# A change to a kernel

A Trainium2 kernel in Tile. Each change is traced through the code before it is run; then its result is given, and at the end why.

## The inputs

From the reference program:

~~~python
D_MODEL = 2048
BATCH = 1
SEQ = 256
DEPTH = 2
DEC_BATCH = 8
DEC_SEQ = 4
PAST_LEN = 2048
PAGE_SIZE = 128
N_MIXERS = 2
N_CONV_LAYERS = (DEPTH + 1) // 2
N_SSM_LAYERS = DEPTH // 2
N_META = 16
D_CONV = D_MODEL
CONV_WIDTH = 3
SSM_GROUP_WIDTH = 16
SSM_GROUPS = D_MODEL // SSM_GROUP_WIDTH
SSM_STATE = 64
D_FF = 4 * D_MODEL
NORM_EPS = 1e-6
kernel_name = "hybrid_shortconv_s5_decoder_step"
~~~

The reference program's inputs, by name, type and shape:

~~~text
x_prompt: float32 [1, 256, 2048]
x_sample: float32 [8, 4, 2048]
state_conv: float32 [1, 8, 2, 2048]
state_ssm_re: float32 [1, 8, 128, 64]
state_ssm_im: float32 [1, 8, 128, 64]
meta_tokens: float32 [16, 2048]
norm_mixer: float32 [2, 2048]
norm_mlp: float32 [2, 2048]
norm_final: float32 [2048]
conv_w_in: float32 [1, 2048, 6144]
conv_w: float32 [1, 3, 2048]
conv_w_out: float32 [1, 2048, 2048]
ssm_lambda_re: float32 [1, 128, 64]
ssm_lambda_im: float32 [1, 128, 64]
ssm_log_step: float32 [1, 128]
ssm_b_re: float32 [1, 128, 64, 16]
ssm_b_im: float32 [1, 128, 64, 16]
ssm_c_re: float32 [1, 128, 16, 64]
ssm_c_im: float32 [1, 128, 16, 64]
ssm_d: float32 [1, 2048]
ssm_glu_w_a: float32 [1, 2048, 2048]
ssm_glu_w_b: float32 [1, 2048, 2048]
mlp_w_up: float32 [2, 2048, 8192]
mlp_w_down: float32 [2, 8192, 2048]
~~~

## The kernel

This version passes the check below. Parts that the changes do not touch are left out, as marked.

~~~python
import math
from contextlib import ExitStack
import concourse.bass as bass
import concourse.tile as tile
from concourse import mybir
from concourse.masks import make_identity
F32 = mybir.dt.float32
F32R = mybir.dt.float32r
I32 = mybir.dt.int32
AF = mybir.ActivationFunctionType
ALU = mybir.AluOpType
PSUM = bass.MemoryType.PSUM
DRAM = bass.MemoryType.DRAM
P = 128
D = 2048
DFF = 8192
NT = D // P
NK = 76
NP = 68
NS = 8
NM = 4
NL = NK - NM
N0 = 4 * NK
N1 = 4 * NL
EPS = 1e-6
LOOK = 2
NRAW = 4
# ... lines 28 to 33 stand in the diff
        self.raw, self.split = {}, {}
        self.idx = 0
        self.ndma = 0
        self.nprep = 0
    def dma_to(self, n):
        while self.ndma < min(n, len(self.slots)):
            r = self.pool.tile([P, 2, 512], F32, tag="raw", name="raw", bufs=NRAW)
            self.nc.sync.dma_start(out=r, in_=self.slots[self.ndma][0])
            self.raw[self.ndma] = r
            self.ndma += 1
    def prep_to(self, n):
        while self.nprep < min(n, len(self.slots)):
            i = self.nprep
            self.dma_to(i + 1)
            r = self.raw.pop(i)
            hi = self.pool.tile([P, 2, 512], F32R, tag="whi", name="whi", bufs=3)
            lo = self.pool.tile([P, 2, 512], F32R, tag="wlo", name="wlo", bufs=3)
            self.nc.scalar.activation(out=hi, in_=r, func=AF.Copy)
            eng = self.nc.gpsimd if self.slots[i][1] == "pool" else self.nc.vector
            eng.tensor_tensor(out=lo, in0=r, in1=hi.bitcast(F32), op=ALU.subtract)
            self.split[i] = (hi, lo)
            self.nprep += 1
    def take(self):
        i = self.idx
        self.prep_to(i + LOOK + 1)
        self.dma_to(i + LOOK + 1 + NRAW)
        self.idx += 1
        return self.split.pop(i)
def build(ctx, tc, I, O, dbg=None):
    nc = tc.nc
    V, S, G, T = nc.vector, nc.scalar, nc.gpsimd, nc.tensor
    cp = ctx.enter_context(tc.tile_pool(name="cp", bufs=1))
    wp = ctx.enter_context(tc.tile_pool(name="wp", bufs=1))
    rp = ctx.enter_context(tc.tile_pool(name="rp", bufs=1))
    tp = ctx.enter_context(tc.tile_pool(name="tp", bufs=2))
    pp = ctx.enter_context(tc.tile_pool(name="pp", bufs=1, space=PSUM))
    dp = ctx.enter_context(tc.tile_pool(name="dp", bufs=1, space=DRAM))
    ctx.enter_context(tc.manual_schedule())
    def psum():
        return pp.tile([P, 512], F32, tag="ps", name="ps", bufs=7)
    def psum1():
        return pp.tile([P, 512], F32, tag="px", name="px", bufs=1)
    slots = []
    def wslot(w, k0, c0, eng="dve"):
        slots.append((w[k0 * P:(k0 + 2) * P, c0:c0 + 512].rearrange("(t p) c -> p t c", p=P), eng))
    def wgroup(w, kts, c0, eng="dve"):
        for k0 in range(kts[0], kts[-1] + 1, 2):
            wslot(w, k0, c0, eng)
    KALL = list(range(NT))
    K1 = list(range(PARTS[0]))
    K2 = list(range(PARTS[0], NT))
    def wmlp(l):
        up, down = I["mlp_w_up"][l], I["mlp_w_down"][l]
        for f in range(9):
            if f < 8:
                for mg in range(2):
                    wgroup(up, KALL, f * 1024 + mg * 512)
            if f > 0:
                for mg in range(4):
                    wgroup(down, list(range((f - 1) * 8, f * 8)), mg * 512)
    w_in = I["conv_w_in"][0]
    for mg in range(4):
        for off in (D, 2 * D, 0):
            wgroup(w_in, KALL, off + mg * 512)
    for mg in range(4):
        wgroup(I["conv_w_out"][0], KALL, mg * 512)
    wmlp(0)
    glu = [(n, mg) for mg in range(4) for n in ("ssm_glu_w_b", "ssm_glu_w_a")]
# ... lines 102 to 108 stand in the diff
    W = WeightStream(nc, wp, slots)
    tasks = []
    bg = []
    heavy = [True]
    def later(fn, delay=1, front=False):
        if front:
            i = 0
            while i < len(tasks) and tasks[i][2]:
                i += 1
            tasks.insert(i, (W.idx + delay, fn, True))
        else:
            tasks.append((W.idx + delay, fn, False))
    pend = []
    def run_pend():
        p = pend[:]
        pend.clear()
        for f in reversed(p):
            f()
    def pop_tasks(n):
        run_pend()
        if tasks and tasks[0][2] and tasks[0][0] <= W.idx:
            tasks.pop(0)[1]()
            if heavy[0]:
                return
        k = 0
        i = 0
        while i < len(tasks) and k < n:
            if not tasks[i][2] and tasks[i][0] <= W.idx:
                tasks.pop(i)[1]()
                k += 1
            else:
                i += 1
    def flush():
        while tasks or pend:
            run_pend()
            if tasks:
                tasks.pop(0)[1]()
    def group(kts, rhs, n, rate=1, fast=False):
        ps = [psum() for _ in range(4)]
        def mm(m, kk, si, hi, lo):
            xh, xl = rhs(kts[si + kk])
            o = ps[m][:, :n]
            wh, wl = hi[:, kk, m * P:(m + 1) * P], lo[:, kk, m * P:(m + 1) * P]
            T.matmul(out=o, lhsT=wh, rhs=xh, start=si == 0 and kk == 0, stop=False)
            T.matmul(out=o, lhsT=wh, rhs=xl, start=False, stop=False)
            T.matmul(out=o, lhsT=wl, rhs=xh, start=False, stop=si + 2 >= len(kts) and kk == 1)
        for si in range(0, len(kts), 2):
            while si == 0 and len(tasks) > 3 and tasks[3][2]:
                tasks.pop(0)[1]()
            run_pend()
            hi, lo = W.take()
            if si + 2 >= len(kts):
                order = [(m, kk) for m in range(4) for kk in range(2)]
            else:
                order = [(m, kk) for kk in range(2) for m in range(4 if si else 3)]
                if si == 0:
                    order += [(3, 0), (3, 1)]
            for m, kk in order[:4]:
                mm(m, kk, si, hi, lo)
            pop_tasks(rate)
            for m, kk in order[4:]:
                mm(m, kk, si, hi, lo)
            if len(tasks) > 5 or fast:
                pop_tasks(rate)
            else:
                run_pend()
            if bg:
                f = bg[0]
                if hasattr(f, "__next__"):
                    if next(f, bg) is bg:
                        bg.pop(0)
                else:
                    bg.pop(0)
                    if f is not None:
                        it = f()
                        if hasattr(it, "__next__"):
                            bg.insert(0, it)
        return ps
# ... lines 187 to 190 left out
    h = cp.tile([P, NT, N0], F32, name="h")
# ... lines 192 to 202 left out
    wps = psum1()
    for _ in range(4):
        T.matmul(out=wps[:, :P], lhsT=ones, rhs=ones, start=True, stop=True)
    wc = tp.tile([P, 1], F32, tag="warm", name="wc")
    S.activation(out=wc, in_=one1, func=AF.Sqrt)
    xin = rp.tile([P, 2 * 8 * N0], F32, tag="HID", name="xin", bufs=2)
    xin2 = rp.tile([P, 2 * 8 * N0], F32, tag="HID", name="xin2", bufs=2)
    xc = [xin[:, 0:4096].rearrange("p (j c) -> p j c", j=4), xin2[:, 0:4096].rearrange("p (j c) -> p j c", j=4)]
    big = rp.tile([P, 12000], F32, tag="BIG", name="big")
    vyr = rp.tile([P, 2112], F32, tag="VYR", name="vyr")
    past = big[:, 6400:6656].rearrange("p (t r) -> p t r", t=NT)
    ncv = big[:, 6656:6944].rearrange("p (t r) -> p t r", t=NT)
    meta = I["meta_tokens"].rearrange("(k j) d -> k j d", j=4)
    xpr = I["x_prompt"][0].rearrange("(k j) d -> k j d", j=4)
    xsm = I["x_sample"]
# ... lines 218 to 222 left out
    S.dma_start(out=xc[0][0:NM, :, 0:256], in_=meta[:, :, 0:256])
    S.dma_start(out=xc[0][NP:NK, :, 0:256], in_=xsm[:, :, 0:256])
    nc.sync.dma_start(out=prow[0:32], in_=I["norm_mixer"].rearrange("l (t p) -> (l t) p", p=P))
    W.dma_to(1)
    load_xp(256, 256)
    load_xp(512, 512)
    W.dma_to(2)
    load_xp(1024, 512)
    W.dma_to(3)
    load_xp(1536, 512)
    W.dma_to(NRAW)
    for hf in range(2):
        c0 = 256 if hf == 0 else 0
        cs = slice(hf * 1024 + c0, hf * 1024 + 1024)
        G.dma_start(out=xc[hf][0:NM, :, c0:], in_=meta[:, :, cs])
        G.dma_start(out=xc[hf][NP:NK, :, c0:], in_=xsm[:, :, cs])
    G.dma_start(out=prow2[0:32], in_=I["norm_mlp"].rearrange("l (t p) -> (l t) p", p=P))
    G.dma_start(out=prow2[32:48], in_=I["norm_final"].rearrange("(t p) -> t p", p=P))
    G.dma_start(out=prow2[48:96], in_=I["conv_w"][0].rearrange("w (t p) -> (w t) p", p=P))
    scv = big[:16, 4096:4096 + D]
    for b in range(2):
        G.dma_start(out=scv[b * NS:(b + 1) * NS, :], in_=I["state_conv"][0][:, b, :])
# ... lines 245 to 257 stand in the diff
        def add():
            (eng if eng is not None and t < 10 else V).tensor_tensor(out=acc[:, :n], in0=acc[:, :n], in1=sq[:, :n], op=ALU.add)
        if eng is None:
            pend.append(add)
        else:
            add()
    def scale_hi(x, t, n, base):
        S.activation(out=cols(x[:, 0, t, :n], n), in_=cols(h[:, t, :], n), func=AF.Copy, scale=pcol(base, t))
    def scale_lo(x, t, n, base):
        V.scalar_tensor_tensor(out=cols(x[:, 1, t, :n], n), in0=cols(h[:, t, :], n), scalar=pcol(base, t),
                               in1=cols(x[:, 0, t, :n], n).bitcast(F32), op0=ALU.mult, op1=ALU.subtract)
    def norm_tile(x, t, n, base, eng=None):
        square_acc(t, n, eng)
        scale_hi(x, t, n, base)
        pend.append(lambda: scale_lo(x, t, n, base))
    def rsqrt_from(ps, s, y, out, then=None):
        V.tensor_scalar(out=s, in0=ps, scalar1=1.0 / D, scalar2=EPS, op0=ALU.mult, op1=ALU.add)
        S.activation(out=out, in_=s, func=AF.Sqrt)
        def rest():
# ... lines 277 to 282 left out
        pend.append(rest)
    def make_rstd(n, then=None):
        ps = psum1()
        T.matmul(out=ps[:, :n], lhsT=ones, rhs=acc[:, :n], start=True, stop=True)
        s = tp.tile([P, N0], F32, tag="sq", name="ns")
        y = tp.tile([P, N0], F32, tag="sq", name="ny")
        rsqrt_from(ps[:, :n], s[:, :n], y[:, :n], rstd[:, :n], then)
    xs = rp.tile([P, 2, NT, N0], F32R, tag="XS", name="xs")
    def params():
        ps = psum1()
        T.transpose(out=ps[:, :32], in_=prow[:32], identity=ident[:32, :32])
        V.tensor_copy(out=pv[:, :32], in_=ps[:, :32])
    def params2():
        ps = psum1()
        T.transpose(out=ps[:, :96], in_=prow2[:96], identity=ident[:96, :96])
        pend.append(lambda: V.tensor_copy(out=pv[:, 32:], in_=ps[:, :96]))
    def load_x(t, ps):
        for j in range(4):
            T.transpose(out=ps[:, j * NK:(j + 1) * NK],
                        in_=xc[t // 8][:NK, j, (t % 8) * P:(t % 8 + 1) * P], identity=ident[:NK, :NK])
        return ps
    def load_cp(t, ps):
        V.tensor_copy(out=h[:, t, :], in_=ps[:, :N0])
        scale_hi(xs, t, N0, MIX)
    def load_tile(t):
        ps = load_x(t, psum1())
        def cp():
            load_cp(t, ps)
            pend.append(lambda: scale_lo(xs, t, N0, MIX))
        pend.append(cp)
# ... lines 313 to 315 left out
    for t in range(1, 4):
        p8.append(load_x(t, psum()))
        load_cp(t, p8[t])
        if t == 1:
            W.prep_to(1)
        scale_lo(xs, t - 1, N0, MIX)
    scale_lo(xs, 3, N0, MIX)
    W.prep_to(2)
    for t in range(4, 8):
        p8.append(load_x(t, psum()))
    W.prep_to(3)
    load_cp(4, p8[4])
    def lo_of(*ts):
        pend.append(lambda: [scale_lo(xs, t, N0, MIX) for t in ts])
    def squares(t, n):
        for u in range(t, t + n):
            square_acc(u, N0, G, False)
    later(lambda: (load_cp(5, p8[5]), lo_of(4, 5)))
    later(lambda: (load_cp(6, p8[6]), load_cp(7, p8[7]), lo_of(6, 7)))
    for t in range(8, NT):
        later(lambda t=t: (load_tile(t), squares(t - 8, 2) if t % 2 == 0 else None))
    for t in range(8, NT, 2):
        later(lambda t=t: squares(t, 2))
    def load_past():
        ps = psum1()
        for t in range(NT):
            T.transpose(out=ps[:, t * 16:(t + 1) * 16], in_=scv[:, t * P:(t + 1) * P], identity=ident[:16, :16])
        pend.append(lambda: V.tensor_copy(out=past, in_=ps[:, :256].rearrange("p (t r) -> p t r", t=NT)))
# ... lines 344 to 347 left out
    d_m1 = dp.tile([NT, 2, 64, 4, 2, 64], F32, name="d_m1")
    d_m2 = dp.tile([NT, 2, 64, 4, 2, 64], F32, name="d_m2")
    d_t = dp.tile([4, 16, P, 4, 16], F32, name="d_t")
    def prep_tasks():
# ... lines 352 to 357 left out
        TWO_PI_C = 2 * math.pi - TWO_PI_A - TWO_PI_B
# ... lines 359 to 361 left out
        def t_alloc():
            st["vy"] = rp.tile([P, 2112], F32, tag="VYR", name="nat")
            st["big"] = rp.tile([P, 12000], F32, tag="BIG", name="prep")
            bg_ = st["big"]
            G.dma_start(out=nat(0), in_=I["ssm_lambda_re"][0])
            G.dma_start(out=nat(1), in_=I["ssm_lambda_im"][0])
            G.dma_start(out=nat(2, 1), in_=I["ssm_log_step"].rearrange("o g -> g o"))
            G.dma_start(out=nat(30, 16), in_=I["ssm_d"][0].rearrange("(g c) -> g c", c=16))
            G.dma_start(out=nat(31, 16), in_=I["norm_mixer"][1].rearrange("(g c) -> g c", c=16))
# ... lines 371 to 463 left out
        def t_w(ri, tau):
# ... lines 465 to 467 left out
            wb = bg_[:, 3072:7168].rearrange("g (p t c) -> g p t c", t=4, c=16)
# ... lines 469 to 473 left out
        def t_wm(ri, tau):
            bg_ = st["big"]
            wb = bg_[:, 3072:7168].rearrange("g (p t c) -> g p t c", t=4, c=16)
# ... lines 477 to 486 left out
        for ri in range(2):
# ... lines 488 to 529 left out
        for ri in range(2):
# ... lines 531 to 553 left out
        def t_kmm(c, part):
# ... lines 555 to 559 left out
            g0 = c * 16 + part * 8
# ... lines 561 to 590 left out
    def split(src, dh, dl):
        S.activation(out=dh, in_=src, func=AF.Copy)
        pend.append(lambda: V.tensor_tensor(out=dl, in0=src, in1=dh.bitcast(F32), op=ALU.subtract))
    def ev_c(t, i, ps):
        if t < 4:
            S.activation(out=ct[i], in_=ps[:, :N0], func=AF.Copy)
        else:
            V.tensor_tensor(out=ct[i], in0=ps[:, :N0], in1=rstd2, op=ALU.mult)
    def ev_h(t, i, ps):
        v = vx[i]
        vn = v[:, 2:6, :].rearrange("p b k -> p (b k)")
        V.tensor_tensor(out=vn, in0=ps[:, :N0], in1=ct[i], op=ALU.mult)
        if t < 4:
            V.tensor_tensor(out=vn, in0=vn, in1=rstd2, op=ALU.mult)
        G.tensor_copy(out=v[:, 0:2, 1:NP], in_=v[:, 4:6, 0:NP - 1])
        G.memset(v[:, 0:2, 0:1], 0.0)
        G.tensor_copy(out=v[:, 0:2, NP:NK], in_=past[:, t, :].rearrange("p (b s) -> p b s", b=2))
        G.tensor_copy(out=ncv[:, t, :].rearrange("p (b k) -> p b k", b=2), in_=v[:, 4:6, NP - 1:NK])
    def taps(t, i):
        v = vx[i].rearrange("p b k -> p (b k)")
        c = ct[i]
        S.activation(out=c, in_=v[:, 0:N0], func=AF.Copy, scale=pcol(CONV, t))
        def rest():
            for w in (1, 2):
                V.scalar_tensor_tensor(out=c, in0=v[:, w * NK:w * NK + N0], scalar=pcol(CONV + 16 * w, t), in1=c,
                                       op0=ALU.mult, op1=ALU.add)
            V.tensor_tensor(out=c, in0=c, in1=rstd, op=ALU.mult)
        pend.append(rest)
    def ev_b(t, i, ps):
        c1 = tp.tile([P, N0], F32, tag="ea", name="c1")
        V.tensor_tensor(out=c1, in0=ps[:, :N0], in1=ct[i], op=ALU.mult)
        zt = z[t // 8]
        split(c1, zt[:, 0, t % 8, :], zt[:, 1, t % 8, :])
    for mg in range(4):
        for part in range(3):
            if mg == 0 and part == 0:
                later(rstd_conv, 7)
            ps = group(KALL, rhs_of(xs), N0, fast=mg == 0 and part == 0)
            if mg % 2 == 0 and part == 2:
                z[mg // 2] = rp.tile([P, 2, 8, N0], F32R, tag="HID", name="z", bufs=2)
            for i in range(4):
                t = mg * 4 + i
                if part == 0:
                    later(lambda t=t, i=i, p=ps[i]: ev_c(t, i, p), front=True)
                    if mg == 0 and i == 3:
                        later(params2)
                        later(load_past)
                elif part == 1:
                    later(lambda t=t, i=i, p=ps[i]: ev_h(t, i, p), front=True)
                    later(lambda t=t, i=i: taps(t, i), 2 + i)
                else:
                    later(lambda t=t, i=i, p=ps[i]: ev_b(t, i, p), front=True)
    def h_add(t, ps, n):
        hv = cols(h[:, t, :], n)
        V.tensor_tensor(out=hv, in0=hv, in1=cols(ps[:, :n], n), op=ALU.add)
    cvt = [None]
    def conv_state_out(c):
        if c == 0:
            cvt[0] = rp.tile([P, 2112], F32, tag="VYR", name="cvt")
        cv = cvt[0]
        ps = psum1()
        for t in range(4):
            T.transpose(out=ps[:18, t * P:(t + 1) * P], in_=ncv[:, c * 4 + t, :], identity=ident)
        def ev():
            S.activation(out=cv[:18, c * 512:(c + 1) * 512], in_=ps[:18, :512], func=AF.Copy)
# ... lines 656 to 659 left out
        pend.append(ev)
    xs_mlp = rp.tile([P, 2, NT, N0], F32R, tag="XS", name="xs_m0")
# ... lines 662 to 664 left out
    for mg in range(4):
        ps = group(KALL, rhs_hid(z), N0)
        for i in range(4):
            later(lambda t=mg * 4 + i, p=ps[i]: ev_out(xs_mlp, t, p, N0, MLP), front=True)
        if mg == 0:
            for c in range(4):
                later(lambda c=c: conv_state_out(c))
    if dbg and dbg.get("stage") == 1:
        flush()
        nc.sync.dma_start(out=dbg["h"], in_=h)
        return
    def ev_up(hb, i, ps, n):
        zt = tp.tile([P, N0], F32, tag="ea", name="zt")
        V.tensor_tensor(out=zt[:, :n], in0=ps[:, :n], in1=rstd[:, :n], op=ALU.mult)
        at = tp.tile([P, N0], F32, tag="eb", name="at")
        V.scalar_tensor_tensor(out=at[:, :n], in0=zt[:, :n], scalar=0.0, in1=zt[:, :n], op0=ALU.max, op1=ALU.mult)
        split(at[:, :n], hb[:, 0, i, :n], hb[:, 1, i, :n])
    def mlp(x, n, base, last_ev):
        later(lambda: make_rstd(n), 5)
        hb = [None] * 8
        for f in range(9):
            if f < 8:
                hb[f] = rp.tile([P, 2, 8, N0], F32R, tag="HID", name="hid", bufs=2)
                for mg in range(2):
                    ps = group(KALL, lambda kt: (x()[:, 0, kt, :n], x()[:, 1, kt, :n]), n)
                    for i in range(4):
                        later(lambda b=hb[f], k=mg * 4 + i, p=ps[i]: ev_up(b, k, p, n), front=True)
            if f > 0:
                b = hb[f - 1]
                for mg in range(4):
                    ps = group(range(8), lambda kt: (b[:, 0, kt, :n], b[:, 1, kt, :n]), n)
                    for i in range(4):
                        t = mg * 4 + i
                        later(lambda t=t, p=ps[i]: h_add(t, p, n), front=True)
                    if f == 8:
                        for i in range(4):
# ... lines 701 to 707 stand in the diff
        vy = rp.tile([P, 2112], F32, tag="VYR", name="vy")
        ssm["vy"] = [vy[:NK, i * 512:(i + 1) * 512] for i in range(4)]
        ssm["nvy"] = 0
        b = rp.tile([P, 12000], F32, tag="BIG", name="ssm_big")
        nq = [p * 4 for p in PARTS]
        o1 = 64 * NK
        ssm["SH"] = [xr[:, o1:o1 + 85 * 2 * nq[0]].rearrange("p (s r q) -> p s r q", s=85, r=2),
                     b[:, 0:85 * 2 * nq[1]].rearrange("p (s r q) -> p s r q", s=85, r=2)]
        ssm["part"] = xr[:, o1:o1 + NPHASE1 * 4 * N1].rearrange("p (a n) -> p a n", n=N1)
        ssm["fin"] = [xr[:, 0:1152], xr[:, 1152:2304]]
        ssm["sg"] = [b[:, i * N1:(i + 1) * N1] for i in range(8)]
# ... lines 719 to 726 stand in the diff
            for g2 in range(2):
                G.memset(sel[:, j, g2 * 64 + j * 16:g2 * 64 + j * 16 + 16], 1.0)
        for pi in range(2):
            G.memset(ssm["SH"][pi][:, 0], 0.0)
        for t in range(5):
            load_m1(t)
        tb = rp.tile([P, 2 * 8 * N0], F32, tag="HID", name="ssm_tb", bufs=2)
        ssm["tmp"] = tb[:, 2816:2816 + 1920]
        pw = ssm["pw"] = [tb[:, i * 1088:(i + 1) * 1088].rearrange("p (s q) -> p s q", q=64) for i in range(2)]
        ssm["st"] = [tb[:, 2176 + i * 320:2176 + (i + 1) * 320] for i in range(2)]
        for i in range(2):
            G.tensor_copy(out=pw[i][:, 0, :], in_=a4[:, 3 * i, :])
        ssm["h0"] = xr[:, 3648:4672].rearrange("p (r a x) -> p r a x", r=2, a=4)
        for ri, n in enumerate(("state_ssm_re", "state_ssm_im")):
            nc.sync.dma_start(out=ssm["h0"][:, ri],
                              in_=I[n][0].rearrange("(a b) (q g) p -> (b q) a (g p)", a=4, g=2))
    def ssm_h0(ri):
        ps = psum1()
        for a in range(4):
            T.transpose(out=ps[:, a * P:(a + 1) * P], in_=ssm["h0"][:, ri, a, :], identity=ident)
        pv_ = ps[:, :512].rearrange("p (s q) -> p s q", s=NS)
        for pi in range(2):
            q0 = 0 if pi == 0 else PARTS[0] * 4
            V.tensor_copy(out=ssm["SH"][pi][:, NP:NK, ri, :], in_=pv_[:, :, q0:q0 + PARTS[pi] * 4])
    def vy_next():
        v = ssm["vy"][ssm["nvy"] % 4]
        ssm["nvy"] += 1
        return v
    def st_a(t, psum=psum):
        ps = psum()
        for j in range(4):
            T.transpose(out=ps[:NK, j * P:(j + 1) * P], in_=h[:, t, j * NK:(j + 1) * NK], identity=ident)
        v = vy_next()
# ... lines 760 to 769 stand in the diff
        for q in range(4):
# ... lines 771 to 790 stand in the diff
    def st_m1(t):
        m = ssm["m1"][t % 5]
        ws = []
        for qq in range(2):
            ps = psum()
            for ql in range(2):
# ... lines 797 to 803 stand in the diff
                S.activation(out=w, in_=ps[:NK, :512], func=AF.Copy)
            ws.append(w)
        ssm[("w", t)] = ws
        if t + 5 < NT:
            load_m1(t + 5)
    def st_m1t(t):
        pi, tl = part_of(t)
        sh = ssm["SH"][pi]
        for qq, w in enumerate(ssm.pop(("w", t))):
            ps = psum()
            for n in range(4):
                T.transpose(out=ps[:, n * NK:(n + 1) * NK], in_=w[:, n * P:(n + 1) * P], identity=ident[:NK, :NK])
            pr = ps[:, :N0].rearrange("p (q r k) -> p q r k", q=2, r=2)
            q0 = tl * 4 + qq * 2
            d1 = sh[:, 1:NP, :, q0:q0 + 2].rearrange("p s r q -> p q r s")
            d2 = sh[:, NK:85, :, q0:q0 + 2].rearrange("p s r q -> p q r s")
            if pi == 0 and qq == 1:
                V.tensor_copy(out=d1, in_=pr[:, :, :, 0:NP - 1])
                V.tensor_copy(out=d2, in_=pr[:, :, :, NP - 1:NK])
# ... lines 823 to 835 stand in the diff
    def powers(n):
        pr, pi_ = ssm["pw"]
        t1 = ssm["st"][0][:, 0:64]
        for o, x, y, op in ((pr, pr, pi_, ALU.subtract), (pi_, pi_, pr, ALU.add)):
            G.tensor_tensor(out=o[:, n, :], in0=x[:, n - 1, :], in1=pr[:, 0, :], op=ALU.mult)
            G.tensor_tensor(out=t1, in0=y[:, n - 1, :], in1=pi_[:, 0, :], op=ALU.mult)
            G.tensor_tensor(out=o[:, n, :], in0=o[:, n, :], in1=t1, op=op)
    def qrange(pi):
# ... lines 844 to 849 stand in the diff
        bv = sh[:, 0:NP].rearrange("p (b s) r q -> p b s r q", b=NBK)
        cnt = [0]
        def tmp(nb):
            i = cnt[0] % 6
            cnt[0] += 1
            return tmp2[:, i * 320:i * 320 + nb * 2 * nq].rearrange("p (b r q) -> p b r q", b=nb, r=2)
        def coef(k, nb):
            return a4[:, 2 * k:2 * k + 2, q0:q0 + nq].unsqueeze(1).to_broadcast([P, nb, 2, nq])
        def step(items):
            us = []
            for prev, dst, nb in items:
# ... lines 861 to 863 left out
                us.append((u, tr, dst))
            for u, tr, dst in us:
                V.tensor_tensor(out=dst, in0=dst, in1=u, op=ALU.add)
            for u, tr, dst in us:
                V.tensor_tensor(out=dst, in0=dst, in1=tr, op=ALU.add)
        for k in range(1, LBK - 1):
            step([(bv[:, :, k], bv[:, :, k + 1], NBK)])
        step([(bv[:, 0:3, LBK - 1], bv[:, 1:4, 0], 3), (bv[:, 3:4, LBK - 1], sh[:, NK:NK + 1], 1)])
        pr, pi_ = (x[:, :, q0:q0 + nq] for x in ssm["pw"])
        def carry(c, dst):
            t = tmp2[:, 1280:1280 + 4 * nq].rearrange("p (a q) -> p a q", a=4)
            e, f = pr[:, LBK - 1], pi_[:, LBK - 1]
            V.tensor_tensor(out=t[:, 0], in0=f, in1=c[:, 1], op=ALU.mult)
            V.tensor_tensor(out=t[:, 1], in0=f, in1=c[:, 0], op=ALU.mult)
            V.tensor_tensor(out=t[:, 2], in0=e, in1=c[:, 0], op=ALU.mult)
            V.tensor_tensor(out=t[:, 3], in0=e, in1=c[:, 1], op=ALU.mult)
            V.tensor_tensor(out=dst[:, 0], in0=dst[:, 0], in1=t[:, 0], op=ALU.subtract)
            V.tensor_tensor(out=dst[:, 1], in0=dst[:, 1], in1=t[:, 1], op=ALU.add)
            V.tensor_tensor(out=dst, in0=dst, in1=t[:, 2:4], op=ALU.add)
        carry(sh[:, LBK], sh[:, 2 * LBK])
# ... lines 884 to 903 stand in the diff
        x, y = (s_[:, 0:NS * nq].rearrange("p (s q) -> p s q", s=NS) for s_ in ssm["st"])
        dst, src = sh[:, NK + 1:NK + 1 + NS], sh[:, NP:NK]
        ar, ai = (a4[:, k, q0:q0 + nq].unsqueeze(1).to_broadcast([P, NS, nq]) for k in (0, 3))
        for ri in range(2):
            d = dst[:, :, ri]
            G.tensor_tensor(out=x, in0=ar, in1=src[:, :, ri], op=ALU.mult)
            G.tensor_tensor(out=y, in0=ai, in1=src[:, :, 1 - ri], op=ALU.mult)
            G.tensor_tensor(out=x, in0=x, in1=y, op=ALU.subtract if ri == 0 else ALU.add)
            G.tensor_tensor(out=d, in0=d, in1=x, op=ALU.add)
# ... lines 913 to 940 stand in the diff
        for i in range(4):
            T.transpose(out=ps[:, i * NK:(i + 1) * NK], in_=y[:, i, :],
                        identity=ident[:NK, :NK])
        gt = tp.tile([P, N0], F32, tag="eb", name="gt")
        S.activation(out=gt[:, :N1].rearrange("p (i k) -> p i k", i=4),
                     in_=ps[:, :N0].rearrange("p (i k) -> p i k", i=4)[:, :, NM:], func=AF.Gelu_apprx_tanh)
        gt_hi, gt_lo = g_at(t)
        S.activation(out=gt_hi, in_=gt[:, :N1], func=AF.Copy)
        G.tensor_tensor(out=gt_lo, in0=gt[:, :N1], in1=gt_hi.bitcast(F32), op=ALU.subtract)
    def warm_sqrt():
        w = tp.tile([P, 1], F32, tag="warm", name="warm")
        S.activation(out=w, in_=one1, func=AF.Sqrt)
    alloc_done = [False]
    def ssm_pre(t):
        def sa():
            if not alloc_done[0]:
                ssm_alloc()
                later(lambda: ssm_h0(0), 3)
                later(lambda: ssm_h0(1), 4)
# ... lines 960 to 987 stand in the diff
        T.matmul(out=ps[:, :NK], lhsT=ssm["sel"][:, j, :], rhs=accv[:, j, :], start=j == 0, stop=j == 3)
# ... lines 989 to 1014 stand in the diff
    def y_run(ts):
        ts = list(ts)
        for n, t in enumerate(ts):
            if ("y", t) not in ssm:
                st_t(t)
            st_y(t)
            if n > 0:
                st_c(ts[n - 1])
        st_c(ts[-1])
    y_run(TP1)
    part = ssm["part"]
    fin = ssm["fin"]
    def fin_copy(pi):
        q0, nq = qrange(pi)
        G.tensor_copy(out=fin[0].rearrange("p (s r q) -> p s r q", s=9, r=2)[:, :, :, q0:q0 + nq],
                      in_=ssm["SH"][pi][:, NK:85])
# ... lines 1031 to 1033 left out
    for gi in range(NPHASE1):
        ps = group(K1, rhs_g, N1, 0)
        for i in range(4):
            S.activation(out=part[:, gi * 4 + i, :], in_=ps[i][:, :N1], func=AF.Copy)
    st_scan_samples(1)
    gh[1] = rp.tile([P, NT, N1], F32R, tag="HID", name="g1", bufs=2)
    y_run(TP2)
    def fin_tr(a):
        ps = psum1()
        n = 4 if a < 2 else 1
        for s in range(n):
            T.transpose(out=ps[:, s * P:(s + 1) * P], in_=fin[0][:, (a * 4 + s) * P:(a * 4 + s + 1) * P], identity=ident)
        S.activation(out=fin[1][:, a * 512:a * 512 + n * P], in_=ps[:, :n * P], func=AF.Copy)
# ... lines 1047 to 1053 left out
    for a in range(3):
        later(lambda a=a: fin_tr(a), 4 + a)
    xs_l1 = [None]
    held = []
    def ev_gb(mg, i, ps, pt):
        sg = ssm["sg"][(mg % 2) * 4 + i]
        src = ps[:, :N1]
        if pt is not None:
            V.tensor_tensor(out=pt, in0=pt, in1=src, op=ALU.add)
            src = pt
        S.activation(out=sg, in_=src, func=AF.Sigmoid)
    def ev_ga(mg, i, ps, pt):
        t = mg * 4 + i
        sg = ssm["sg"][(mg % 2) * 4 + i]
        src = ps[:, :N1]
        if pt is not None:
            V.tensor_tensor(out=pt, in0=pt, in1=src, op=ALU.add)
            src = pt
        V.tensor_tensor(out=sg, in0=sg, in1=src, op=ALU.mult)
        hv = cols(h[:, t, :], N1)
        V.tensor_tensor(out=hv, in0=hv, in1=cols(sg, N1), op=ALU.add)
        (held if hold[0] else tasks).append((W.idx, lambda: norm_l1(t), False))
    def norm_l1(t):
        if xs_l1[0] is None:
            xs_l1[0] = rp.tile([P, 2, NT, N0], F32R, tag="XS", name="xs_m1")
        norm_tile(xs_l1[0], t, N1, MLP + 16)
    hold = [True]
    for gi, (n, mg) in enumerate(glu):
        if gi == NPHASE1 + 1:
            hold[0] = False
            tasks.extend(held)
        ps = group(K2 if gi < NPHASE1 else KALL, rhs_g, N1)
        for i in range(4):
            pt = part[:, gi * 4 + i, :] if gi < NPHASE1 else None
            if n == "ssm_glu_w_b":
                later(lambda mg=mg, i=i, p=ps[i], pt=pt: ev_gb(mg, i, p, pt), front=True)
            else:
                later(lambda mg=mg, i=i, p=ps[i], pt=pt: ev_ga(mg, i, p, pt), front=True)
    fb = {}
    def fin_ev(t):
        def fe():
            if "xf" not in fb:
                fb["xf"] = rp.tile([P, 2 * NT * N0], F32, tag="XS", name="xf")
                fb["out"] = rp.tile([P, 12000], F32, tag="BIG", name="yout")
            square_acc(t, N1)
            S.activation(out=cols(fb["xf"][:, t * N1:(t + 1) * N1], N1), in_=cols(h[:, t, :], N1), func=AF.Copy,
                         scale=pcol(FIN, t))
        later(fe)
    mlp(lambda: xs_l1[0], N1, MLP + 16, fin_ev)
    flush()
    xf, yo = fb["xf"], fb["out"]
    warm_sqrt()
    psr = psum()
    accv = acc[:, :N1].rearrange("p (j k) -> p j k", j=4)
    for j in range(4):
        T.matmul(out=psr[:NL, j:j + 1], lhsT=accv[:, j, :], rhs=one1, start=True, stop=True)
    rk = rstd[:NL, 0:4]
    rsqrt_from(psr[:NL, 0:4], rstd[:NL, 4:8], rstd[:NL, 8:12], rk)
    run_pend()
    ov = yo[:NL, 0:4 * D].rearrange("k (j d) -> k j d", j=4)
    yp = O[0][0].rearrange("(k j) d -> k j d", j=4)
    for mg in range(4):
        for j in range(4):
            ps = psum()
            for i in range(4):
                t = mg * 4 + i
                T.transpose(out=ps[:NL, i * P:(i + 1) * P], in_=xf[:, t * N1 + j * NL:t * N1 + (j + 1) * NL], identity=ident)
            dst = ov[:, j, mg * 512:(mg + 1) * 512]
            if j % 2:
                V.tensor_scalar(out=dst, in0=ps[:NL, :512], scalar1=rk[:, j:j + 1], scalar2=None, op0=ALU.mult)
            else:
                S.activation(out=dst, in_=ps[:NL, :512], func=AF.Copy, scale=rk[:, j:j + 1])
        cs = slice(mg * 512, mg * 512 + 512)
        nc.sync.dma_start(out=yp[:, :, cs], in_=ov[0:64, :, cs])
        S.dma_start(out=O[1][:, :, cs], in_=ov[64:72, :, cs])
# ... lines 1129 to 1134 left out
def kernel(**inputs):
# ... lines 1136 to 1144 left out
    for i, s in enumerate(_OUTS):
        outs.append(nc.dram_tensor(f"out_{i}", s, F32, kind="ExternalOutput").ap())
# ... lines 1147 to 1150 left out
~~~

## The check

Each version is built for the chip and then run in the instruction-level simulator with its race detector on. The run must end, and the outputs must be finite and agree with the reference within bounds. A version can fail by a data race, a semaphore race, a deadlock, NaN or inf, wrong values, a read of memory that it has not written, or a refusal by the build. The simulator fills memory that was never written with NaN and refuses most reads of bytes that still belong to an earlier tile. Tile gives a tile its slot at its first write; tiles of one tag take their slots in the order in which the code first writes them, while other ready work may be reordered; a deadlock over slots is found when the kernel is built.

## Change 1, to the kernel above

~~~diff
--- before.py
+++ after.py
@@ -28,6 +28,7 @@
 PARTS = (6, 10)
 NPHASE1 = 4
 BGOFF = 8
+R1, R2 = 1, 2
 class WeightStream:
     def __init__(self, nc, pool, slots):
         self.nc, self.pool, self.slots = nc, pool, slots
@@ -102,7 +103,9 @@
     for n, mg in glu[:NPHASE1]:
         wgroup(I[n][0], K1, mg * 512, "pool")
     for n, mg in glu[:NPHASE1]:
-        wgroup(I[n][0], K2, mg * 512)
+        first = n == glu[0][0] and mg == 0
+        wgroup(I[n][0], K2[:6], mg * 512, "pool" if first else "dve")
+        wgroup(I[n][0], K2[6:], mg * 512)
     for n, mg in glu[NPHASE1:]:
         wgroup(I[n][0], KALL, mg * 512)
     wmlp(1)
@@ -245,13 +248,13 @@
     def cols(ap, n):
         v = ap.rearrange("p (j k) -> p j k", j=4)
         return v[:, :, v.shape[2] - n // 4:]
-    def square_acc(t, n, eng=None, first=None):
+    def square_acc(t, n, eng=None, first=None, tag="sq"):
         hv, av = cols(h[:, t, :], n), cols(acc[:, :n], n)
         if t == 0 if first is None else first:
             S.activation(out=av, in_=hv, func=AF.Square)
             return
         if eng is None:
-            sq = tp.tile([P, N0], F32, tag="sq", name="sq")
+            sq = tp.tile([P, N0], F32, tag=tag, name="sq")
         else:
             sq = big[:, 7000 + t * N0:7000 + (t + 1) * N0]
         S.activation(out=cols(sq[:, :n], n), in_=hv, func=AF.Square)
@@ -701,7 +704,7 @@
                             last_ev(mg * 4 + i)
     ssm = {}
     gh = [None, None]
-    SPLIT = 12
+    SPLIT = 8
     def ssm_alloc():
         xr = ssm["xr"] = rp.tile([P, 2 * NT * N0], F32, tag="XS", name="ssm_xr")
         ssm["U"] = xr[:, 0:64 * NK].rearrange("p (q k) -> p q k", q=64)
@@ -719,8 +722,8 @@
         blk = b[:, 6800:6800 + 5120].rearrange("p (n m) -> p n m", m=P)
         G.memset(b[:, 6800:6800 + 5120], 0.0)
         ssm["m1"] = [blk[:, 8 * i:8 * i + 8, :] for i in range(5)]
-        ssm["m2"] = [blk[:, 8 * i:8 * i + 8, :] for i in range(2)]
-        ssm["tt"] = [blk[:, 16 + 4 * i:20 + 4 * i, :] for i in range(6)]
+        ssm["m2"] = [blk[:, 8 * i:8 * i + 8, :] for i in range(3)]
+        ssm["tt"] = [blk[:, 24 + 4 * i:28 + 4 * i, :] for i in range(4)]
         sel = ssm["sel"] = xr[:, 9216:9728].rearrange("p (j m) -> p j m", j=4)
         G.memset(sel, 0.0)
         for j in range(4):
@@ -760,10 +763,12 @@
         ssm[("v", t)] = v
         src = ps[:NK, :512].rearrange("k (j g c) -> k g j c", j=4, g=8)
         dst = v.rearrange("k (g j c) -> k g j c", g=8, j=4)
-        if t % 2 and t < SPLIT:
-            pend.append(lambda: V.tensor_copy(out=dst, in_=src))
+        pend.append(lambda: copy_on(t % 2 and t < SPLIT, dst, src))
+    def copy_on(dve, dst, src):
+        if dve:
+            V.tensor_copy(out=dst, in_=src)
         else:
-            pend.append(lambda: S.activation(out=dst, in_=src, func=AF.Copy))
+            S.activation(out=dst, in_=src, func=AF.Copy)
     def st_b(t, psum=psum):
         v = ssm.pop(("v", t))
         ps = psum()
@@ -771,20 +776,17 @@
             T.transpose(out=ps[:, q * NK:(q + 1) * NK], in_=v[:, q * P:(q + 1) * P], identity=ident[:NK, :NK])
         dst = ssm["U"][:, t * 4:t * 4 + 4, :]
         src = ps[:, :N0].rearrange("p (q k) -> p q k", q=4)
-        if t % 2:
-            pend.append(lambda: S.activation(out=dst, in_=src, func=AF.Copy))
-        else:
-            pend.append(lambda: V.tensor_copy(out=dst, in_=src))
+        pend.append(lambda: copy_on(t % 2 == 0 and t < SPLIT, dst, src))
     HALF = (slice(0, 64), slice(64, 128))
     def load_m1(t):
         for g2, g in enumerate(HALF):
             nc.sync.dma_start(out=ssm["m1"][t % 5][g, :, g], in_=d_m1[t, g2].rearrange("x q r p -> x (q r) p"))
     def load_m2(t):
         for g2, g in enumerate(HALF):
-            nc.sync.dma_start(out=ssm["m2"][t % 2][g, :, g], in_=d_m2[t, g2].rearrange("x q r p -> x (q r) p"))
+            nc.sync.dma_start(out=ssm["m2"][t % 3][g, :, g], in_=d_m2[t, g2].rearrange("x q r p -> x (q r) p"))
     def load_t(t):
         for g2, g in enumerate(HALF):
-            nc.sync.dma_start(out=ssm["tt"][t % 6][g, :, g],
+            nc.sync.dma_start(out=ssm["tt"][t % 4][g, :, g],
                               in_=d_t.rearrange("j c g i e -> (j c) g (i e)")[:, t * 8 + g2:t * 8 + 8:2, :])
     def part_of(t):
         return (0, t) if t < PARTS[0] else (1, t - PARTS[0])
@@ -797,7 +799,7 @@
                 q = qq * 2 + ql
                 T.matmul(out=ps[:NK, ql * 256:(ql + 1) * 256], lhsT=ssm["U"][:, t * 4 + q, :],
                          rhs=m[:, q * 2:q * 2 + 2, :], start=True, stop=True)
-            w = vy_next()
+            w = wring[(t * 2 + qq) % 8]
             if t < PARTS[0] and qq == 1:
                 V.tensor_copy(out=w, in_=ps[:NK, :512])
             else:
@@ -823,13 +825,12 @@
             else:
                 S.activation(out=d1, in_=pr[:, :, :, 0:NP - 1], func=AF.Copy)
                 S.activation(out=d2, in_=pr[:, :, :, NP - 1:NK], func=AF.Copy)
-    def m1_run(ts, also=()):
-        also = list(also)
-        n = -(-len(also) // len(ts))
+    def m1_run(ts, side, rate):
         for t in ts:
             st_m1(t)
-            for _ in range(min(n, len(also))):
-                scale_u(also.pop(0))
+            for _ in range(min(rate, len(side))):
+                side.pop(0)()
+                run_pend()
             if t > ts[0]:
                 st_m1t(t - 1)
         st_m1t(ts[-1])
@@ -844,6 +845,7 @@
         q0 = 0 if pi == 0 else PARTS[0] * 4
         return q0, PARTS[pi] * 4
     NBK, LBK = 4, 17
+    QCUT = [((0, 12), (12, 24)), ((0, 20), (20, 40))]
     def st_scan(pi):
         sh = ssm["SH"][pi]
         q0, nq = qrange(pi)
@@ -884,20 +886,21 @@
         carry(sh[:, 2 * LBK], sh[:, 3 * LBK])
         carry(sh[:, 3 * LBK], sh[:, NK])
         n = LBK - 1
-        t1 = tmp2[:, 0:n * nq].rearrange("p (s q) -> p s q", q=nq)
-        t2 = tmp2[:, 640:640 + n * nq].rearrange("p (s q) -> p s q", q=nq)
-        t3 = tmp2[:, 1280:1280 + n * nq].rearrange("p (s q) -> p s q", q=nq)
-        for b in range(1, NBK):
-            c = [bv[:, b, 0, ri].unsqueeze(1).to_broadcast([P, n, nq]) for ri in range(2)]
-            hr, hi_ = bv[:, b, 1:LBK, 0], bv[:, b, 1:LBK, 1]
-            V.tensor_tensor(out=t1, in0=pr[:, 0:n], in1=c[0], op=ALU.mult)
-            V.tensor_tensor(out=t2, in0=pi_[:, 0:n], in1=c[1], op=ALU.mult)
-            V.tensor_tensor(out=t3, in0=pr[:, 0:n], in1=c[1], op=ALU.mult)
-            V.tensor_tensor(out=hr, in0=hr, in1=t1, op=ALU.add)
-            V.tensor_tensor(out=t1, in0=pi_[:, 0:n], in1=c[0], op=ALU.mult)
-            V.tensor_tensor(out=hi_, in0=hi_, in1=t3, op=ALU.add)
-            V.tensor_tensor(out=hr, in0=hr, in1=t2, op=ALU.subtract)
-            V.tensor_tensor(out=hi_, in0=hi_, in1=t1, op=ALU.add)
+        for qa, qb in QCUT[pi]:
+            m = qb - qa
+            t1, t2, t3 = (tmp2[:, i * 640:i * 640 + n * m].rearrange("p (s q) -> p s q", q=m) for i in range(3))
+            er, ei = pr[:, 0:n, qa:qb], pi_[:, 0:n, qa:qb]
+            for b in range(1, NBK):
+                c = [bv[:, b, 0, ri, qa:qb].unsqueeze(1).to_broadcast([P, n, m]) for ri in range(2)]
+                hr, hi_ = bv[:, b, 1:LBK, 0, qa:qb], bv[:, b, 1:LBK, 1, qa:qb]
+                V.tensor_tensor(out=t1, in0=er, in1=c[0], op=ALU.mult)
+                V.tensor_tensor(out=t2, in0=ei, in1=c[1], op=ALU.mult)
+                V.tensor_tensor(out=t3, in0=er, in1=c[1], op=ALU.mult)
+                V.tensor_tensor(out=hr, in0=hr, in1=t1, op=ALU.add)
+                V.tensor_tensor(out=t1, in0=ei, in1=c[0], op=ALU.mult)
+                V.tensor_tensor(out=hi_, in0=hi_, in1=t3, op=ALU.add)
+                V.tensor_tensor(out=hr, in0=hr, in1=t2, op=ALU.subtract)
+                V.tensor_tensor(out=hi_, in0=hi_, in1=t1, op=ALU.add)
     def st_scan_samples(pi):
         sh = ssm["SH"][pi]
         q0, nq = qrange(pi)
@@ -913,28 +916,23 @@
     def st_t(t):
         ps = ssm[("y", t)] = psum()
         for ql in range(4):
-            T.matmul(out=ps[:NK, ql * P:(ql + 1) * P], lhsT=ssm["U"][:, t * 4 + ql, :], rhs=ssm["tt"][t % 6][:, ql, :],
+            T.matmul(out=ps[:NK, ql * P:(ql + 1) * P], lhsT=ssm["U"][:, t * 4 + ql, :], rhs=ssm["tt"][t % 4][:, ql, :],
                      start=ql == 0, stop=False)
-        if t + 6 < NT:
-            load_t(t + 6)
+        if t + 4 < NT:
+            load_t(t + 4)
     def st_y(t):
         pi, tl = part_of(t)
         ps = ssm.pop(("y", t))
         for n in range(8):
             T.matmul(out=ps[:NK, n // 2 * P:(n // 2 + 1) * P], lhsT=ssm["SH"][pi][:, 0:NK, n % 2, tl * 4 + n // 2],
-                     rhs=ssm["m2"][t % 2][:, n, :], start=False, stop=n == 7)
-        if t + 2 < NT:
-            load_m2(t + 2)
+                     rhs=ssm["m2"][t % 3][:, n, :], start=False, stop=n == 7)
+        if t + 3 < NT:
+            load_m2(t + 3)
         y = ssm[("yt", t)] = vy_next()
         S.activation(out=y.rearrange("k (i g c) -> k g i c", i=4, g=8),
                      in_=ps[:NK, :512].rearrange("k (g i c) -> k g i c", g=8, i=4), func=AF.Copy)
     def g_at(t):
-        p0 = PARTS[0]
-        if t < p0:
-            return gh[0][:, t, :], gh[0][:, p0 + t, :]
-        n = NT - 2 * p0
-        hi = gh[1][:, t - p0, :]
-        return hi, (gh[0][:, p0 + t, :] if t < p0 + n else gh[1][:, t, :])
+        return gh[t // 8][:, t % 8, :], gh[t // 8][:, 8 + t % 8, :]
     def st_c(t):
         y = ssm.pop(("yt", t)).rearrange("k (i x) -> k i x", i=4)
         ps = psum()
@@ -960,28 +958,27 @@
                 for n in range(1, LBK):
                     powers(n)
                 alloc_done[0] = True
-            square_acc(t, N0)
+            square_acc(t, N0, tag="ea" if t % 2 and t >= SPLIT else "sq")
+            if t == 5:
+                warm_sqrt()
             if t < SPLIT:
                 st_a(t, psum1)
-            if t == 11:
-                warm_sqrt()
+        later(sa, 1, t >= SPLIT)
         if t < SPLIT:
-            later(sa, 1)
             later(lambda: st_b(t, psum1), 2)
-        else:
-            later(sa, 1)
     heavy[0] = False
     bg += [None] * BGOFF + prep_tasks()
     mlp(lambda: xs_mlp, N0, MLP, ssm_pre)
     assert not bg
+    rest = list(range(SPLIT, NT))
+    for t in rest[:3]:
+        st_a(t)
+    ev = pend[::-1]
+    pend.clear()
     flush()
-    if dbg and dbg.get("stage") == 2:
-        nc.sync.dma_start(out=dbg["h"], in_=h)
-        return
-    for t in range(SPLIT, NT):
-        st_a(t)
-        if t == SPLIT + 1:
-            run_pend()
+    st_a(rest[3])
+    pend.extend(ev)
+    run_pend()
     ps = psum()
     accv = acc.rearrange("p (j k) -> p j k", j=4)
     for j in range(4):
@@ -989,26 +986,42 @@
     rT = rstd2[:, :NK]
     rsqrt_from(ps[:, :NK], rstd2[:, NK:2 * NK], rstd2[:, 2 * NK:3 * NK], rT)
     run_pend()
-    for t in range(SPLIT, NT):
+    for t in rest[:4]:
         st_b(t)
-    run_pend()
+    st_a(12)
+    st_a(13)
+    st_a(14)
+    evs = pend[:]
+    pend.clear()
     tmp2 = ssm["tmp"]
-    gh[0] = rp.tile([P, NT, N1], F32R, tag="HID", name="g0", bufs=2)
+    sc_eng = [V]
     def scale_u(t):
         u = ssm["U"][:, t * 4:t * 4 + 4, :]
-        V.tensor_tensor(out=u, in0=u, in1=rT.unsqueeze(1).to_broadcast([P, 4, NK]), op=ALU.mult)
+        sc_eng[0].tensor_tensor(out=u, in0=u, in1=rT.unsqueeze(1).to_broadcast([P, 4, NK]), op=ALU.mult)
     TP1 = range(PARTS[0])
     TP2 = range(PARTS[0], NT)
-    for t in TP1:
+    wb = rp.tile([P, 2 * 8 * N0], F32, tag="HID", name="wb", bufs=2)
+    wring = [wb[:NK, i * 512:(i + 1) * 512] for i in range(8)]
+    scale_u(0)
+    for f in evs[:4]:
+        f()
+    for t in range(1, PARTS[0]):
         scale_u(t)
-    m1_run(TP1, TP2)
+    for f in evs[4:]:
+        f()
+    side = [(st_b, 12), (st_a, 15), (scale_u, 6), (scale_u, 7), (st_b, 13), (scale_u, 8), (scale_u, 9),
+            (st_b, 14), (scale_u, 10), (scale_u, 11), (st_b, 15), (scale_u, 12), (scale_u, 13), (scale_u, 14), (scale_u, 15)]
+    side = [lambda f=f, t=t: f(t) for f, t in side]
+    m1_run(TP1, side, R1)
+    sc_eng[0] = G
     st_scan(0)
-    m1_run(TP2)
+    m1_run(TP2, side, R2)
+    gh[0] = rp.tile([P, NT, N1], F32R, tag="HID", name="g0", bufs=2)
     st_scan_samples(0)
     st_scan(1)
-    for t in range(6):
+    for t in range(4):
         load_t(t)
-    for t in range(2):
+    for t in range(3):
         load_m2(t)
     for t in range(5):
         st_t(t)
~~~

### Trace

1. Hunks in order:
 - `R1, R2 = 1, 2`: side-work rates.
 - `wgroup(K2[:6])` and `K2[6:]`: the same weight slots, with some lo splits moved to GpSimd.
 - `square_acc(tag=)`: scratch tag "sq" or "ea".
 - `SPLIT` 12→8.
 - m2 goes to 3 slots and tt to 4 inside `blk`.
 - `copy_on`: the engine of the `st_a`/`st_b` evictions.
 - `st_m1` writes `wring` (HID tag) instead of the `vy` ring.
 - `m1_run` takes a side list.
 - `QCUT`: the scan's last stage in q halves.
 - m2/tt indices; `g_at` in halves of 8.
 - `ssm_pre`: front tasks for t>=8.
 - The tail: deferred evictions, `wb`, moved `gh[0]`, moved scales.

2. Weight slots. K2 is 6..15. `K2[:6]` gives k0 = 6, 8, 10 and `K2[6:]` gives 12, 14: five slots in the old order, and `group(K2)` takes five. GpSimd reads r and hi in SBUF, which is legal. Its wlo slot for i+2 waits only on the matmuls of i-1, issued earlier. Closed.

3. `blk` has 40 rows. m2 uses 0..23, tt uses 24+4i up to 39, and m1 uses all 40. Do the off-diagonal halves stay zero? Every load writes only `[g, :, g]`, so the one memset holds. tt: `load_t(0..3)`; `st_t(0)` loads t=4 into slot 0 after its matmuls, and `st_t(4)` reads slot 0. m2: `st_y(t)` loads t+3 into slot t%3. The last load is t=15 in both. All loads stand after `m1_run(TP2)` in the code, so Tile orders them against the m1 readers.

4. Does `st_a(8)` before `flush()` read h[8] too early? Run the queue. Before the last down group (mg=3) the fronts are h_add 8..11 and then sa 8..11, followed by about five older entries (stb5, sa6, stb6, sa7, stb7). At si=0 `while ... tasks[3][2]` pops five: h_add 8..11 and sa8. So h 8..11 is final before the last group's matmuls. The pops of that group then take sa9+stb5, sa10+sa6, sa11+stb6, sa7, stb7, with `run_pend` closing the last trip because `len(tasks)` is small.

5. Can `ev = pend[::-1]` hold back a px eviction while `flush` writes px again, which has one slot? By step 4 pend is empty when the group returns, so ev holds only the copies of st_a 8, 9, 10. What is left in tasks is h_add 12..15 and sa 12..15, and sa at t>=8 calls no `st_a`. No px write meets a deferred reader.

6. Tag "ps", 7 slots. The last group holds 4 and st_a 8..10 take 3: seven. `flush` issues h_add 12..15 on VectorE, none of which needs the deferred copies, so four are freed before `st_a(11)`. `pend.extend(ev)` gives [c11, c10, c9, c8], which `run_pend` reverses to 8, 9, 10, 11. Then one for the sum, read in `rsqrt_from`. Then st_b 8..11 (4) and st_a 12..14 (3): seven again, and no further psum is asked for until `evs` has been run. The first side item comes after that. No cycle.

7. The vy ring of 4. st_a 0..7 use 8 entries, so t uses slot t%4 throughout. t=12, 13, 14 reuse the slots of 8, 9, 10, whose `st_b` reads stand earlier. t=15 takes slot 3, read by `st_b(11)` earlier. `st_y` begins at nvy=16, slot 0, last read by `st_b(12)`. `st_m1` no longer draws on it.

8. Side order. TP1 at rate 1: b12, a15, s6, s7, b13, s8. TP2 at rate 2: at t=6 s9, b14; t=7 s10, s11; t=8 b15, s12; t=9 s13, s14; t=10 s15. `st_m1(6)` needs s6, done in TP1; `st_m1(8)` needs s8, done; `st_m1(9)` needs s9, done at t=6; `st_m1(15)` needs s15, done at t=10. Each s follows its b, and `run_pend` after each item runs the eviction first. s8 needs the U of 8, written by `evs[:4]`. From TP2 on, the scales go to GpSimd over U and rT, both SBUF. Nothing is missed or doubled: 0; 1..5; 6..15.

9. h0 lies in xr 3648:4672, which is U for t=12 on (12·304 = 3648). `ssm_h0` runs as a task in the mg=2 group, long before `st_b(12)` writes. Closed.

10. HID tag, 2 slots: `ssm_tb`, then `wb`, `g0`, `g1`. `wb` takes hb[7]'s slot after the last down group. 8·512 = 4096 words fit in 4864. `wring[(t*2+qq)%8]` repeats after four t, while the read trails by one. `g0` is first written in `st_c(0)`. Must it wait for `ssm_tb`, which `st_scan_samples(1)` still uses after `y_run(TP1)`? If slots rotated strictly, GpSimd's `gt_lo` for t=0 would stand ahead of that scan and hang. But slots come from a free pool on release, and `wb` is finished after `st_m1t(15)`, so `g0` takes its slot. `g1` is first written in `st_c(8)`, after `st_scan_samples(1)`, the printed last use of tb. This stays the least certain point.

11. `g_at`: t=0..7 in gh[0], rows t and 8+t; 8..15 in gh[1]. Sixteen rows each, no collision. K1 reads only gh[0] rows 0..5 and 8..13. `y_run(TP2)` writes 6 and 7 into gh[0] and the rest into gh[1], assigned before. `rhs_g` is on left-out lines; nothing is inferred from it.

12. Scan: 16·20 = 320 words per temporary at offsets 0, 640, 1280 of 1920. er, ei, c and hr are all [P, 16, m]; the cuts cover 24 and 40. The q columns are independent, and c is entry 0 of each block, not written by this stage (rows 1..16). Values are unchanged.

13. Scratch: "ea" and "sq" tiles are both [P, N0] F32 with two slots; in a pop at most two "sq" are pending (sa10, sa6), with sa8's add already run. `warm_sqrt` moves only. `copy_on` sends PSUM reads to ScalarE or VectorE, both legal. `acc` is complete after `flush`, ahead of the sum matmuls.

14. Weighing: no certain fault is found. The riskiest new access is `g0` sharing HID with `wb` while `ssm_tb` lives; it closes on `wb`'s last read in `st_m1t(ts[-1])` and on allocation from the free pool. Should it fail, a slot deadlock would be the form. The forecast is a pass.

Verdict before the run: it passes the check (chance of passing: 77 in 100).

### Result

The version passed the check.

## Why change 1 passed

A near version deadlocked:

~~~text
DeadlockException: Deadlock detected!
Tile px_13676 (needed by I-13677, InstMatmult from kernel.py::762) is waiting for a slot of tag 'px' (without tag= or offset=, a tile's tag is its name) of pool 'pp' (bufs=1); all of that tag's slots are held by px_13671.
If the tiles on a line above must be live at the same time, raise bufs= for their tag or give some of them another tag.
  line 1160, in kernel: with tile.TileContext(nc) as tc, ExitStack() as ctx:
~~~

From that version to this one (the hunks that bear on the fault; 12 others are left out):

~~~diff
--- before.py
+++ after.py
@@ -120,5 +122,4 @@
         else:
             tasks.append((W.idx + delay, fn, False))
-    lows = []
     pend = []
     def run_pend():
@@ -141,6 +142,4 @@
             else:
                 i += 1
-        if k < n and lows and lows[0][0] <= W.idx:
-            lows.pop(0)[1]()
     def flush():
         while tasks or pend:
@@ -173,5 +172,5 @@
             for m, kk in order[4:]:
                 mm(m, kk, si, hi, lo)
-            if len(tasks) > 5 or fast or lows:
+            if len(tasks) > 5 or fast:
                 pop_tasks(rate)
             else:
@@ -963,11 +959,12 @@
                     powers(n)
                 alloc_done[0] = True
-            square_acc(t, N0, tag="ea" if t % 2 and t > 11 else "sq")
+            square_acc(t, N0, tag="ea" if t % 2 and t >= SPLIT else "sq")
             if t == 5:
                 warm_sqrt()
             if t < SPLIT:
-                lows.append((W.idx, lambda: st_a(t, psum1)))
-                lows.append((W.idx + 1, lambda: st_b(t, psum1)))
-        later(sa, 1)
+                st_a(t, psum1)
+        later(sa, 1, t >= SPLIT)
+        if t < SPLIT:
+            later(lambda: st_b(t, psum1), 2)
     heavy[0] = False
     bg += [None] * BGOFF + prep_tasks()
@@ -975,20 +972,12 @@
     assert not bg
     rest = list(range(SPLIT, NT))
-    print("lows", len(lows), "tasks", len(tasks))
-    for _, f in lows:
-        f()
-        run_pend()
-    for t in rest[:2]:
+    for t in rest[:3]:
         st_a(t)
-    ev = pend[:]
+    ev = pend[::-1]
     pend.clear()
     flush()
-    for t in rest[2:4]:
-        st_a(t)
-    pend += ev[::-1]
+    st_a(rest[3])
+    pend.extend(ev)
     run_pend()
-    if dbg and dbg.get("stage") == 2:
-        nc.sync.dma_start(out=dbg["h"], in_=h)
-        return
     ps = psum()
     accv = acc.rearrange("p (j k) -> p j k", j=4)
~~~

The weak place is the one-slot tag `px`. `st_a(t, psum1)` and `st_b(t, psum1)` fill it and leave the reader that frees it as a closure in `pend`. From the code and the message: with every engine held to the written order and `run_pend` reversing the list, a second `psum1()` tile should not be written until that closure has been issued, or its own copy can stand ahead of that closure's on the same engine.

Here both stay in `tasks`. `pop_tasks` begins with `run_pend()` and runs at most one of them. The last group starts with stb5, sa6, stb6, sa7, stb7 queued. With one task per pop, stb7 falls on trip four, where `len(tasks) > 5` is false and `run_pend()` closes the trip. After `mlp`, `pend` is empty, `st_a(8..10)` use `psum()`, and `flush()` has no `px` user left.

The near version put them in `lows`. Its `if len(tasks) > 5 or fast or lows` makes a trip end in `pop_tasks`, whose last act is a `lows` item with no `run_pend()` after it. The loop after `mlp` then calls `f()` before `run_pend()`. px_13671 and px_13676 leave room for exactly four instructions, four transposes and no eviction. Line 762 there, by the hunk offsets, is `st_a`'s transpose, so the holder is likely the preceding `st_b`. Tile found it at build; nothing reached a chip.

The trace in hindsight. The forecast was right. Steps 4 and 5 decided it: the queue, recounted from the first down group of f=8, leaves those five older entries, drained with `pend` empty, and step 5 asked exactly the question on which the near version died. Step 10 rested on free-pool allocation for HID; the pass settles for the build that `g0` beside `ssm_tb` does not deadlock. Step 11's rows read by K1 rested on the left-out `rhs_g`; correct outputs agree with it.

To carry over. When work that fills a single-slot PSUM tag and defers its eviction is moved to another queue or drain loop, check that the deferred list is run before each next tile of that tag, including on leaving the group loop.
